# Two-layer transformer block with differential attention, masked attention and gated convolution

A Trainium2 kernel in Tile, and a series of changes to it. Each change is traced through the code, then its result is given.

The kernel runs two layers over 256 tokens of width 2048; each layer projects the activations, runs four differential and eight masked attention heads and a gated causal convolution, projects the joined result, and adds a scaled residual before a layer norm. Every weight group is loaded into a "raw" tile and split into a rounded part and a remainder in the tags "hi" and "lo", and TensorE sums three products per term in the two-bank "acc" PSUM tiles. The `Stream` object `st` decides when groups are loaded and split: `pump` works ahead within `N_HI` slots, `get` splits on demand, and `done` drops a group. Head, convolution and set-up steps wait in `ticks` and are issued between the matmuls of the projections. Semaphores and slot waits are generated from the tile accesses, so the order of the code and the number of slots per tag decide what can run.

## The inputs

The reference program's inputs, by name, type and shape:

~~~text
x: float32 [1, 256, 2048]
w_in: float32 [2, 2048, 7680]
diff_lambda: float32 [2, 4, 64]
diff_head_gain: float32 [2, 128]
conv_dw: float32 [2, 31, 512]
conv_b: float32 [2, 512]
conv_ln_g: float32 [2, 512]
conv_ln_b: float32 [2, 512]
conv_pw: float32 [2, 512, 512]
w_out: float32 [2, 2048, 2048]
ln_g: float32 [2, 2048]
ln_b: float32 [2, 2048]
rel_bias: float32 [32, 12]
~~~

## The kernel

This version passes the check below.

~~~python
import math
from collections import deque
from contextlib import ExitStack
import concourse.bass as bass
import concourse.tile as tile
from concourse import mybir
from concourse._compat import with_exitstack
F32 = mybir.dt.float32
F32R = mybir.dt.float32r
AF = mybir.ActivationFunctionType
OP = mybir.AluOpType
AX = mybir.AxisListType
D = 2048
S = 256
DEPTH = 2
KT = D // 128
AH, BH = 4, 8
HD = 128
CW = 31
DC = 512
D_IN = 7680
NH = AH + BH
NB = 32
EPS = 1e-5
ALPHA = (2 * DEPTH) ** 0.25
LAM_INIT = [0.8 - 0.6 * math.exp(-0.3 * i) for i in range(DEPTH)]
OFF = dict(aq=0, ak=512, av=1024, ag=1536, bq=2048, bk=3072, bv=4096, bg=5120, cu=6144, cglu=6656, cg=7168)
NEG = -1e30
NREV = 384
N_RAW = 5
N_HI = 6
N_U4 = 9
SLACK = 1
N_WARM = 12
@with_exitstack
def kernel_body(
    ctx: ExitStack,
    tc: tile.TileContext,
    x: bass.AP,
    xt: bass.AP,
    w_in: bass.AP,
    w_out: bass.AP,
    conv_pw: bass.AP,
    chan: bass.AP,
    diff_lambda: bass.AP,
    ln_g: bass.AP,
    ln_b: bass.AP,
    rel_bias: bass.AP,
    onehot: bass.AP,
    rowmask: bass.AP,
    ident_in: bass.AP,
    out: bass.AP,
):
    nc = tc.nc
    const = ctx.enter_context(tc.tile_pool(name="const", bufs=1))
    wp = ctx.enter_context(tc.tile_pool(name="wp", bufs=1))
    big = ctx.enter_context(tc.tile_pool(name="big", bufs=1))
    work = ctx.enter_context(tc.tile_pool(name="work", bufs=1))
    dram = ctx.enter_context(tc.tile_pool(name="dram", bufs=1, space=bass.MemoryType.DRAM))
    psum = ctx.enter_context(tc.tile_pool(name="psum", bufs=1, space=bass.MemoryType.PSUM))
    ctx.enter_context(tc.manual_schedule())
    def acc_tile():
        return psum.tile([128, 4, 256], F32, tag="acc", name="acc", bufs=2)
    def aux_tile():
        return psum.tile([128, 512], F32, tag="aux", name="aux", bufs=4)
    def u4(name, dt=F32):
        return work.tile([128, 1024], dt, tag="u4", name=name, bufs=N_U4)
    def v4(t, n):
        return t.rearrange("p (a b) -> p a b", a=n)
    xx = big.tile([128, KT, 2, S], F32R, name="xx")
    xh, xl = xx[:, :, 0, :], xx[:, :, 1, :]
    yh = big.tile([128, KT, S], F32R, name="yh")
    yl = big.tile([128, KT, S], F32R, name="yl")
    bias = big.tile([128, NH, S], F32, name="bias")
    hpad = big.tile([128, 4, CW - 1 + S], F32, name="hpad")
    x_mid = dram.tile([S, D], F32, name="x_mid")
    rev_d = dram.tile([NH, NREV], F32, name="rev_d")
    ident = const.tile([128, 128], F32, name="ident")
    ones = const.tile([128, 128], F32, name="ones")
    chp = const.tile([128, DEPTH, 4 * (CW + 3) + 1], F32, name="chp")
    gain = const.tile([128, DEPTH], F32, name="gain")
    cwh = const.tile([128, DEPTH, 4 * CW], F32, name="cwh")
    lam = const.tile([128, DEPTH], F32, name="lam")
    mhalf = const.tile([128, 2], F32, name="mhalf")
    epst = const.tile([128, 1], F32, name="epst")
    groups = []
    class Stream:
        def __init__(self):
            self.nd = self.ns = self.rel = 0
            self.raw, self.hi, self.lo = {}, {}, {}
        def pump(self, slack=SLACK, limit=None):
            n = 0
            while self.ns < len(groups) and self.ns < self.rel + N_HI - slack:
                if limit is not None and n >= limit:
                    break
                self.dma(self.ns + 1)
                self.split()
                n += 1
            self.dma(self.ns + N_RAW - 1)
        def dma(self, upto):
            while self.nd < min(upto, len(groups)):
                src, shp = groups[self.nd]
                t = self.raw[self.nd] = wp.tile([128] + shp, F32, tag="raw", name="wraw", bufs=N_RAW)
                nc.sync.dma_start(out=t, in_=src)
                self.nd += 1
        def dma_part(self, g, i, eng):
            src, shp = groups[g]
            if i == 0:
                self.raw[g] = wp.tile([128] + shp, F32, tag="raw", name="wraw", bufs=N_RAW)
            eng.dma_start(out=self.raw[g][:, i], in_=src[:, i])
            self.nd = g + i
        def tiles(self, g):
            shp = groups[g][1]
            self.hi[g] = wp.tile([128] + shp, F32R, tag="hi", name="whi", bufs=N_HI)
            self.lo[g] = wp.tile([128] + shp, F32R, tag="lo", name="wlo", bufs=N_HI)
        def split_part(self, g, i):
            if i == 0:
                self.tiles(g)
            r, h, l = self.raw[g][:, i], self.hi[g][:, i], self.lo[g][:, i]
            nc.scalar.copy(h, r)
            if i == 1:
                self.raw.pop(g)
                self.ns = g + 1
            return lambda: nc.vector.tensor_tensor(l, r, h.bitcast(F32), OP.subtract)
        def split(self):
            g = self.ns
            r = self.raw.pop(g)
            self.tiles(g)
            h, l = self.hi[g], self.lo[g]
            nc.scalar.copy(h, r)
            nc.vector.tensor_tensor(l, r, h.bitcast(F32), OP.subtract)
            self.ns += 1
        def get(self, g):
            while self.ns <= g:
                self.dma(self.ns + 1)
                self.split()
            return self.hi[g], self.lo[g]
        def done(self, g):
            self.hi.pop(g)
            self.lo.pop(g)
            self.rel = g + 1
    st = Stream()
    def add_groups(src, c0, ncols, korder, kper):
        ids = []
        for i in range(0, len(korder), kper):
            k0 = korder[i]
            ap = src[k0 * 128:(k0 + kper) * 128, c0:c0 + ncols].rearrange("(k p) c -> p k c", p=128)
            ids.append(len(groups))
            groups.append((ap, [kper, ncols]))
        return ids
    KALL = list(range(KT))
    KOUT0 = [0, 1, 2, 3, 12, 13, 14, 15, 4, 5, 6, 7, 8, 9, 10, 11]
    plan = []
    for l in range(DEPTH):
        p = {}
        w = w_in[l]
        if l == 0:
            p["av"] = add_groups(w, OFF["av"], 512, KALL, 2)
        else:
            p["av0"] = add_groups(w, OFF["av"], 256, KALL, 4)
            p["av1"] = add_groups(w, OFF["av"] + 256, 256, KALL, 4)
        for c, o in (("cglu", 0), ("cu", 0), ("ag", 0), ("aq", 0), ("ak", 0),
                     ("bv", 0), ("bg", 0), ("bq", 0), ("bk", 0),
                     ("bv", 512), ("bg", 512), ("bq", 512), ("bk", 512), ("cg", 0)):
            if c == "bv":
                p[c, o // 512] = add_groups(w, OFF[c] + o, 512, KALL, 2)
            else:
                p[c, o // 512] = [add_groups(w, OFF[c] + o + 256 * j, 256, KALL, 4) for j in range(2)]
        p["pw"] = add_groups(conv_pw[l], 0, 512, list(range(4)), 2)
        for n in range(3):
            p["o", n] = add_groups(w_out[l], n * 512, 512, KOUT0 if n == 0 else KALL, 2)
        p["o3a"] = add_groups(w_out[l], 1536, 256, KALL, 4)
        p["o3b"] = add_groups(w_out[l], 1792, 256, KALL, 4)
        plan.append(p)
    ticks = deque()
    def tick():
        if ticks:
            for f in ticks.popleft():
                f()
    def at(i, f):
        while len(ticks) <= i:
            ticks.append([])
        ticks[i].append(f)
    def flush():
        while ticks:
            tick()
    def mm3(o, ah, al, bh, bl, start, stop, skip=False):
        nc.tensor.matmul(out=o, lhsT=ah, rhs=bh, start=start, stop=False, skip_group_check=skip)
        nc.tensor.matmul(out=o, lhsT=ah, rhs=bl, start=False, stop=False, skip_group_check=skip)
        nc.tensor.matmul(out=o, lhsT=al, rhs=bh, start=False, stop=stop, skip_group_check=skip)
    def half_w(ids, m2, nk=KT):
        acc = acc_tile().rearrange("p (b i) s -> p b i s", b=2)
        kper = nk // len(ids)
        for i, g in enumerate(ids):
            wh, wl = st.get(g)
            steps = [(kk, b) for kk in range(kper) for b in range(2)]
            for kk, b in steps:
                nc.tensor.matmul(out=acc[:, b], lhsT=wh[:, kk, b * 128:(b + 1) * 128], rhs=m2[:, i * kper + kk],
                                 start=i == kk == 0, stop=False, skip_group_check=True)
            tick()
            for kk, b in steps:
                nc.tensor.matmul(out=acc[:, b, 1], lhsT=wl[:, kk, b * 128:(b + 1) * 128],
                                 rhs=m2[:, i * kper + kk, 0], start=False,
                                 stop=i == len(ids) - 1 and kk == kper - 1, skip_group_check=True)
            st.done(g)
            tick()
            st.pump()
        return acc
    def chunk_w(ids, mh, ml, nk=KT):
        acc = acc_tile()
        k = 0
        for g in ids:
            wh, wl = st.get(g)
            for kk in range(nk // len(ids)):
                for b in range(4):
                    cs = slice(b * 128, (b + 1) * 128)
                    mm3(acc[:, b, :], wh[:, kk, cs], wl[:, kk, cs], mh[:, k, :], ml[:, k, :],
                        k == 0 and b % 2 == 0, k == nk - 1, skip=True)
                k += 1
                tick()
            st.done(g)
            st.pump()
        return acc
    def chunk_x(ids, mh, ml, korder, n=512, late=0):
        acc = acc_tile().rearrange("p (t a) b -> p t (a b)", t=2)
        i = 0
        for g in ids:
            wh, wl = st.get(g)
            for kk in range(KT // len(ids)):
                k = korder[i]
                if i < late:
                    for a, b in ((mh, wh), (ml, wh), (mh, wl)):
                        for t in range(2):
                            nc.tensor.matmul(out=acc[:, t, 0:n], lhsT=a[:, k, t * 128:(t + 1) * 128],
                                             rhs=b[:, kk, :], start=i == 0 and a is mh and b is wh, stop=False)
                else:
                    for t in range(2):
                        ts = slice(t * 128, (t + 1) * 128)
                        mm3(acc[:, t, 0:n], mh[:, k, ts], ml[:, k, ts], wh[:, kk, :], wl[:, kk, :],
                            i == 0, i == KT - 1)
                i += 1
                tick()
            st.done(g)
            st.pump()
        return acc
    def half_steps(ids, mh, ml, t, o, gi):
        ts = slice(t * 128, (t + 1) * 128)
        wh, wl = st.get(ids[gi])
        for i, (m, w) in enumerate(((mh, wh), (mh, wl), (ml, wh))):
            for kk in range(4):
                nc.tensor.matmul(out=o, lhsT=m[:, gi * 4 + kk, ts], rhs=w[:, kk, :],
                                 start=(gi == 0 and i == 0 and kk == 0), stop=(gi == 3 and i == 2 and kk == 3))
    def stage_y(kt, y):
        nc.scalar.copy(yh[:, kt, :], y)
        nc.vector.tensor_tensor(yl[:, kt, :], y, yh[:, kt, :].bitcast(F32), OP.subtract)
    def ytile():
        return work.tile([128, S], F32, tag="y", name="y", bufs=2)
    def b_head(h, q, k, v, g, t0):
        j = h % 4
        d = {}
        bh = AH + h
        def s0():
            p = d["ps"] = aux_tile()
            nc.tensor.matmul(out=p[:, 0:128], lhsT=q[:, j, 0:128], rhs=k[:, j, 0:128], start=True, stop=True)
            nc.tensor.matmul(out=p[:, 128:384], lhsT=q[:, j, 128:256], rhs=k[:, j, :], start=True, stop=True)
        def s1():
            s = d["s"] = work.tile([128, 768], F32, tag="s", name="s", bufs=3)
            m = d["m"] = work.tile([128, 16], F32, tag="st", name="st", bufs=4)
            p = d.pop("ps")
            nc.vector.tensor_tensor_reduce(s[:, 0:128], p[:, 0:128], bias[:, bh, 128:256], 1.0, -3e38,
                                           OP.add, OP.max, m[:, 0:1])
            nc.vector.tensor_tensor_reduce(s[:, 128:384], p[:, 128:384], bias[:, bh, :], 1.0, -3e38,
                                           OP.add, OP.max, m[:, 1:2])
            nc.vector.tensor_scalar(m[:, 2:4], m[:, 0:2], -1.0, None, OP.mult)
        def s2():
            s, m = d["s"], d["m"]
            nc.scalar.activation(s[:, 0:128], s[:, 0:128], AF.Exp, bias=m[:, 2:3], accum_out=m[:, 4:5])
            nc.scalar.activation(s[:, 128:384], s[:, 128:384], AF.Exp, bias=m[:, 3:4], accum_out=m[:, 5:6])
        def s3():
            s, m = d["s"], d["m"]
            nc.vector.reciprocal(m[:, 6:8], m[:, 4:6])
            nc.vector.tensor_scalar(s[:, 0:128], s[:, 0:128], m[:, 6:7], None, OP.mult)
            nc.vector.tensor_scalar(s[:, 128:384], s[:, 128:384], m[:, 7:8], None, OP.mult)
        def s4():
            s = d.pop("s")
            p = d["pt"] = aux_tile()
            for i in range(3):
                nc.tensor.transpose(p[:, i * 128:(i + 1) * 128], s[:, i * 128:(i + 1) * 128], ident)
        def s5():
            pt = d["pts"] = work.tile([128, 384], F32, tag="pt", name="pt", bufs=2)
            nc.scalar.copy(pt, d.pop("pt")[:, 0:384])
        def s6():
            pt = d.pop("pts")
            o = d["o"] = aux_tile()
            hs = slice(j * 128, (j + 1) * 128)
            nc.tensor.matmul(out=o[:, 0:256], lhsT=v[:, 0, hs], rhs=pt[:, 0:256], start=True, stop=False)
            nc.tensor.matmul(out=o[:, 128:256], lhsT=v[:, 1, hs], rhs=pt[:, 256:384], start=False, stop=True)
        def s7():
            y = d["y"] = ytile()
            nc.vector.scalar_tensor_tensor(y, d.pop("o")[:, 0:256], 0.5, g[:, j, :], OP.mult, OP.mult)
        def s8():
            stage_y(4 + h, d.pop("y"))
        for i, f in zip((0, 1, 3, 4, 6, 7, 9, 10, 12), (s0, s1, s2, s3, s4, s5, s6, s7, s8)):
            at(t0 + i, f)
    def a_head(l, h, q, k, v, g, t0):
        d = {}
        def s0():
            d["p"] = [aux_tile(), aux_tile()]
            for o, ts, n in ((0, slice(0, 128), 128), (128, slice(128, 256), 256)):
                for c in range(2):
                    cs = slice(64 * c, 64 * c + 64)
                    nc.tensor.matmul(out=d["p"][c][:, o:o + n], lhsT=q[cs, h, ts], rhs=k[cs, h, 0:n],
                                     start=True, stop=True)
        def s1():
            s = d["s"] = work.tile([128, 768], F32, tag="s", name="s", bufs=3)
            m = d["m"] = work.tile([128, 32], F32, tag="sa", name="sa", bufs=3)
            for c in range(2):
                nc.vector.tensor_tensor_reduce(s[:, c * 128:(c + 1) * 128], d["p"][c][:, 0:128],
                                               bias[:, h, 128:256], 1.0, -3e38, OP.add, OP.max, m[:, c:c + 1])
        def s2():
            s, m = d["s"], d["m"]
            p = d.pop("p")
            for c in range(2):
                nc.vector.tensor_tensor_reduce(s[:, 256 + c * 256:512 + c * 256], p[c][:, 128:384],
                                               bias[:, h, :], 1.0, -3e38, OP.add, OP.max, m[:, 2 + c:3 + c])
            nc.vector.tensor_scalar(m[:, 4:8], m[:, 0:4], -1.0, None, OP.mult)
        def ex(c):
            s, m = d["s"], d["m"]
            sl = slice(c * 128, (c + 1) * 128) if c < 2 else slice((c - 1) * 256, c * 256)
            nc.scalar.activation(s[:, sl], s[:, sl], AF.Exp, bias=m[:, 4 + c:5 + c], accum_out=m[:, 8 + c:9 + c])
        def s3():
            ex(0)
            ex(1)
        def s4():
            ex(2)
            ex(3)
        def s5():
            s, m = d["s"], d["m"]
            nc.vector.reciprocal(m[:, 12:16], m[:, 8:12])
            nc.vector.tensor_scalar(m[:, 16:20], m[:, 12:16], lam[:, l:l + 1], None, OP.mult)
            nc.vector.tensor_scalar(s[:, 128:256], s[:, 128:256], m[:, 17:18], None, OP.mult)
            nc.vector.tensor_scalar(s[:, 512:768], s[:, 512:768], m[:, 19:20], None, OP.mult)
        def s6():
            s, m = d["s"], d["m"]
            nc.vector.scalar_tensor_tensor(s[:, 0:128], s[:, 0:128], m[:, 12:13], s[:, 128:256],
                                           OP.mult, OP.subtract)
            nc.vector.scalar_tensor_tensor(s[:, 256:512], s[:, 256:512], m[:, 14:15], s[:, 512:768],
                                           OP.mult, OP.subtract)
        def s7():
            s = d.pop("s")
            p = d["pt"] = aux_tile()
            for i, o in enumerate((0, 256, 384)):
                nc.tensor.transpose(p[:, i * 128:(i + 1) * 128], s[:, o:o + 128], ident)
        def s8():
            pt = d["pts"] = work.tile([128, 384], F32, tag="pt", name="pt", bufs=2)
            nc.scalar.copy(pt, d.pop("pt")[:, 0:384])
        def s9():
            pt = d.pop("pts")
            o = d["o"] = aux_tile()
            hs = slice(h * 128, (h + 1) * 128)
            nc.tensor.matmul(out=o[:, 0:128], lhsT=pt[:, 0:128], rhs=v[:, 0, hs], start=True, stop=True)
            nc.tensor.matmul(out=o[:, 128:256], lhsT=pt[:, 128:256], rhs=v[:, 0, hs], start=True, stop=False)
            nc.tensor.matmul(out=o[:, 128:256], lhsT=pt[:, 256:384], rhs=v[:, 1, hs], start=False, stop=True)
        def s10():
            m, o = d["m"], d["o"]
            y = d["y"] = ytile()
            for t in range(2):
                nc.scalar.activation(y[:, t * 128:(t + 1) * 128], o[:, t * 128:(t + 1) * 128], AF.Square,
                                     accum_out=m[:, 20 + t:21 + t])
            nc.vector.tensor_scalar(m[:, 22:24], m[:, 20:22], 1.0 / HD, EPS, OP.mult, OP.add)
            nc.gpsimd.tensor_tensor(m[:, 24:26], m[:, 22:24], mhalf[:, 0:2], OP.pow)
        def s11():
            m, o, y = d["m"], d.pop("o"), d["y"]
            for t in range(2):
                nc.scalar.activation(y[:, t * 128:(t + 1) * 128], o[:, t * 128:(t + 1) * 128], AF.Copy,
                                     scale=m[:, 24 + t:25 + t])
        def s12():
            y = d.pop("y")
            p = d["yt"] = aux_tile()
            for t in range(2):
                nc.tensor.transpose(p[:, t * 128:(t + 1) * 128], y[:, t * 128:(t + 1) * 128], ident)
        def s13():
            y = d["y"] = ytile()
            nc.vector.scalar_tensor_tensor(y, d.pop("yt")[:, 0:256], gain[:, l:l + 1], g[:, h, :],
                                           OP.mult, OP.mult)
        def s14():
            stage_y(h, d.pop("y"))
        for i, f in zip((0, 1, 2, 4, 5, 7, 8, 10, 11, 13, 14, 16, 18, 19, 20),
                        (s0, s1, s2, s3, s4, s5, s6, s7, s8, s9, s10, s11, s12, s13, s14)):
            at(t0 + i, f)
    def whole(z, acc, scale=None):
        if scale is None:
            nc.scalar.copy(z, acc[:, :, 1])
            nc.vector.tensor_tensor(z, acc[:, :, 0], z, OP.add)
        else:
            nc.scalar.activation(z, acc[:, :, 1], AF.Copy, scale=scale)
            nc.vector.scalar_tensor_tensor(z, acc[:, :, 0], scale, z, OP.mult, OP.add)
    def gate(ids, m2, name):
        tv = v4(u4(name), 4)
        for j in range(2):
            z = tv[:, 2 * j:2 * j + 2, :]
            whole(z, half_w(ids[j], m2))
            d = {}
            def s0(z=z, d=d):
                d["t"] = work.tile([128, 768], F32, tag="s", name="s", bufs=3)[:, 0:512].rearrange(
                    "p (b s) -> p b s", b=2)
                nc.scalar.activation(d["t"], z, AF.Tanh, scale=0.5)
            def s1(z=z, d=d):
                nc.vector.scalar_tensor_tensor(z, d["t"], 1.0, z, OP.add, OP.mult)
            at(1, s0)
            at(2, s1)
        return tv
    def evac(ids, m2, name, scale=None):
        tv = v4(u4(name), 4)
        for j in range(2):
            whole(tv[:, 2 * j:2 * j + 2, :], half_w(ids[j], m2), scale)
        return tv
    def evac_v(acc, name):
        t = v4(u4(name), 2)
        nc.scalar.copy(t, acc)
        return t
    def conv_start(l, P):
        tg = v4(u4("tg"), 4)
        for j in range(2):
            z = tg[:, 2 * j:2 * j + 2, :]
            whole(z, half_w(P["cglu", 0][j], xx))
            nc.scalar.activation(z, z, AF.Tanh, scale=0.5)
        for j in range(2):
            z = hpad[:, 2 * j:2 * j + 2, CW - 1:]
            whole(z, half_w(P["cu", 0][j], xx))
            nc.vector.scalar_tensor_tensor(z, tg[:, 2 * j:2 * j + 2, :], 1.0, z, OP.add, OP.mult)
    def conv_taps(l, d):
        fs = []
        d["acc"] = v4(u4("cacc"), 4)
        def tap(b, j):
            a = d["acc"][:, b, :]
            h = hpad[:, b, j:j + S]
            w = cwh[:, l, b * CW + j:b * CW + j + 1]
            if j == 0:
                nc.vector.tensor_scalar(a, h, w, chp[:, l, 4 * CW + b:4 * CW + b + 1], OP.mult, OP.add)
            else:
                nc.vector.scalar_tensor_tensor(a, h, w, a, OP.mult, OP.add)
        for b in range(4):
            for j in range(CW):
                fs.append(lambda b=b, j=j: tap(b, j))
        return fs
    def conv_tail(l, d, t0):
        def s0():
            cs = d["cs"] = ytile()
            nc.vector.tensor_reduce(cs, d["acc"].rearrange("p b t -> p t b"), axis=AX.X, op=OP.add)
        def s1():
            p = d["mu"] = aux_tile()
            nc.tensor.matmul(out=p[:, 0:256], lhsT=ones, rhs=d.pop("cs"), start=True, stop=True)
        def s2():
            a = d["acc"]
            nc.vector.tensor_tensor(a, a, d.pop("mu")[:, None, 0:256].to_broadcast([128, 4, S]), OP.subtract)
        def s3():
            t = d["sq"] = v4(u4("csq"), 4)
            nc.scalar.activation(t, d["acc"], AF.Square)
        def s4():
            cs = d["cs"] = ytile()
            nc.vector.tensor_reduce(cs, d.pop("sq").rearrange("p b t -> p t b"), axis=AX.X, op=OP.add)
        def s5():
            p = d["var"] = aux_tile()
            cs = d.pop("cs")
            for t in range(2):
                nc.tensor.matmul(out=p[:, t:t + 1], lhsT=cs[:, t * 128:(t + 1) * 128], rhs=ones[:, 0:1],
                                 start=True, stop=True)
        def s6():
            m = d["m"] = work.tile([128, 16], F32, tag="st", name="st", bufs=4)
            nc.vector.tensor_scalar(m[:, 0:2], d.pop("var")[:, 0:2], EPS, None, OP.add)
            nc.gpsimd.tensor_tensor(m[:, 2:4], m[:, 0:2], mhalf, OP.pow)
        def s7a():
            p = d["r"] = aux_tile()
            m = d.pop("m")
            for t in range(2):
                nc.tensor.transpose(p[:, t * 128:(t + 1) * 128], m[:, 2 + t:3 + t].to_broadcast([128, 128]), ident)
        def s7():
            a = d["acc"]
            nc.vector.tensor_tensor(a, a, d.pop("r")[:, None, 0:256].to_broadcast([128, 4, S]), OP.mult)
        def s8():
            a = d["acc"]
            o = 4 * CW
            for b in range(4):
                nc.scalar.activation(a[:, b, :], a[:, b, :], AF.Identity, scale=chp[:, l, o + 4 + b:o + 5 + b],
                                     bias=chp[:, l, o + 8 + b:o + 9 + b])
        def s9():
            t = d["t"] = v4(u4("ct"), 4)
            nc.scalar.activation(t, d["acc"], AF.Tanh, scale=0.5)
        def s10():
            t = d["t"]
            nc.vector.scalar_tensor_tensor(t, t, 1.0, d.pop("acc"), OP.add, OP.mult)
        def s11():
            t = d.pop("t")
            hh = d["hh"] = v4(u4("hh", F32R), 4)
            hl = d["hl"] = v4(u4("hl", F32R), 4)
            nc.scalar.copy(hh, t)
            nc.vector.tensor_tensor(hl, t, hh.bitcast(F32), OP.subtract)
        for i, f in zip((0, 2, 3, 4, 5, 7, 8, 11, 12, 13, 14, 15, 16),
                        (s0, s1, s2, s3, s4, s5, s6, s7a, s7, s8, s9, s10, s11)):
            at(t0 + i, f)
    class Norm:
        def __init__(self, l):
            self.l = l
            self.r, self.gb = [], []
            self.bn = [work.tile([128, 8, 6], F32, tag=f"bn{t}", name="bn", bufs=1) for t in range(2)]
            self.m = [work.tile([128, 8], F32, tag=f"mv{t}", name="mv", bufs=1) for t in range(2)]
            self.src = x if l == 0 else x_mid
        def load(self, n):
            r = v4(u4("rt"), 2)
            self.r.append(r)
            nc.gpsimd.dma_start(out=r, in_=self.src[:, n * 512:(n + 1) * 512].rearrange("(t p) c -> p t c", p=128))
        def load_gb(self):
            for n in range(4):
                t = v4(u4("gb"), 2)
                self.gb.append(t)
                for i, a in enumerate((ln_g, ln_b)):
                    nc.gpsimd.dma_start(out=t[:, i, :], in_=bass.AP(tensor=a.tensor,
                                                                    offset=a.offset + self.l * D + n * 512,
                                                                    ap=[[0, 128], [1, 512]]))
        def add(self, t, h, ps):
            r = self.r[h // 2][:, t, (h % 2) * 256:(h % 2 + 1) * 256]
            nc.vector.scalar_tensor_tensor(r, r, ALPHA, ps, OP.mult, OP.add)
            nc.vector.bn_stats(self.bn[t][:, h, :], r)
        def aggr(self, t):
            m = self.m[t]
            nc.vector.bn_aggr(m[:, 0:2], self.bn[t])
            nc.vector.tensor_scalar(m[:, 2:3], m[:, 1:2], EPS, None, OP.add)
        def rstd(self, t):
            m = self.m[t]
            nc.gpsimd.tensor_tensor(m[:, 3:4], m[:, 2:3], mhalf[:, 0:1], OP.pow)
        def center(self, t, n):
            r = self.r[n][:, t, :]
            nc.vector.scalar_tensor_tensor(r, r, self.m[t][:, 0:1], self.gb[n][:, 0, :], OP.subtract, OP.mult)
        def scale(self, t, n):
            r = self.r[n][:, t, :]
            nc.scalar.activation(r, r, AF.Copy, scale=self.m[t][:, 3:4])
        def shift(self, t, n):
            r = self.r[n][:, t, :]
            nc.gpsimd.tensor_tensor(r, r, self.gb[n][:, 1, :], OP.add)
        def scale_shift(self, t, n):
            r = self.r[n][:, t, :]
            nc.vector.scalar_tensor_tensor(r, r, self.m[t][:, 3:4], self.gb[n][:, 1, :], OP.mult, OP.add)
        def store(self, eng, dst, t, n):
            eng.dma_start(out=dst[t * 128:(t + 1) * 128, n * 512:(n + 1) * 512], in_=self.r[n][:, t, :])
        def spread(self, t):
            m = self.m[t]
            nc.vector.bn_aggr(m[:, 0:2], self.bn[t])
            nc.scalar.activation(m[:, 5:6], m[:, 1:2], AF.Sqrt, bias=epst)
        def invert(self, t):
            m = self.m[t]
            nc.vector.reciprocal(m[:, 3:4], m[:, 5:6])
        def prepare(self):
            nc.scalar.activation(self.m[0][:, 5:6], epst, AF.Sqrt)
            self.gbrow = [stile(), stile()]
            for n in range(2):
                for i, a in enumerate((ln_g, ln_b)):
                    nc.gpsimd.dma_start(out=self.gbrow[n][i:i + 1, 0:512],
                                        in_=bass.AP(tensor=a.tensor, offset=a.offset + self.l * D + n * 512,
                                                    ap=[[0, 1], [1, 512]]))
                r = self.r[n][:, 1, :]
                nc.vector.tensor_tensor(r, r, self.gb[n][:, 0, :], OP.mult)
        def turn(self, t, n):
            p = self.p = getattr(self, "p", {})
            p[t, n] = aux_tile()
            for i in range(4):
                nc.tensor.transpose(p[t, n][:, i * 128:(i + 1) * 128], self.r[n][:, t, i * 128:(i + 1) * 128], ident)
        def split_hi(self, t, n):
            nc.scalar.copy(xh[:, n * 4:(n + 1) * 4, t * 128:(t + 1) * 128], v4(self.p[t, n], 4))
        def split_lo(self, t, n):
            sl = (slice(None), slice(n * 4, (n + 1) * 4), slice(t * 128, (t + 1) * 128))
            nc.vector.tensor_tensor(xl[sl], v4(self.p.pop((t, n)), 4), xh[sl].bitcast(F32), OP.subtract)
    xr = [v4(u4("xr"), 4) for i in range(4)]
    z = work.tile([128, 512], mybir.dt.bfloat16, tag="pt", name="z", bufs=2)
    nc.vector.memset(z, 0.0)
    wps = aux_tile()
    for i in range(N_WARM):
        nc.tensor.matmul(out=wps[:, 0:256], lhsT=z[:, 0:128], rhs=z[:, 0:256], start=True, stop=True)
    xparts = [(i, i + 1) for i in range(4)] + [(2 * i, 2 * i + 2) for i in range(2, 8)]
    for i, (a, b) in enumerate(xparts):
        nc.sync.dma_start(out=xr[a // 4][:, a % 4:a % 4 + b - a, :], in_=xt[:, a:b, :])
        if i < 4:
            st.dma_part(i // 2, i % 2, nc.sync if i else nc.scalar)
        else:
            st.dma(min(i - 1, N_RAW))
    def stile():
        return work.tile([128, 768], F32, tag="s", name="s", bufs=3)
    ohs, rm, dl = stile(), stile(), stile()
    nd = DEPTH * 4 * 64
    def load_small():
        nc.sync.dma_start(out=ohs[0:NB, 0:NREV], in_=onehot)
        nc.sync.dma_start(out=ohs[0:NB, NREV:NREV + NH], in_=rel_bias)
        nc.sync.dma_start(out=rm[0:NH, 0:NREV], in_=rowmask)
        nc.sync.dma_start(out=ident, in_=ident_in[0])
        nc.sync.dma_start(out=dl[:, 0:nd], in_=bass.AP(tensor=diff_lambda.tensor, offset=diff_lambda.offset,
                                                       ap=[[0, 128], [1, nd]]))
        nc.sync.dma_start(out=chp, in_=chan)
    nc.gpsimd.memset(ones, 1.0 / DC)
    nc.gpsimd.memset(mhalf, -0.5)
    nc.gpsimd.memset(epst, EPS)
    nc.gpsimd.memset(hpad[:, :, 0:CW - 1], 0.0)
    for i, (a, b) in enumerate(xparts):
        xs = xr[a // 4][:, a % 4:a % 4 + b - a, :]
        nc.scalar.copy(xh[:, a:b, :], xs)
        low = st.split_part(i // 2, i % 2) if i < 4 else None
        nc.vector.tensor_tensor(xl[:, a:b, :], xs, xh[:, a:b, :].bitcast(F32), OP.subtract)
        if low:
            low()
        else:
            st.pump(limit=1)
    st.pump()
    flips = []
    def setup_bias():
        p = aux_tile()
        nc.tensor.matmul(out=p[0:NH, 0:NREV], lhsT=ohs[0:NB, NREV:NREV + NH], rhs=ohs[0:NB, 0:NREV],
                         start=True, stop=True)
        r2 = stile()
        nc.vector.tensor_tensor(r2[0:NH, NREV - 1::-1], p[0:NH, 0:NREV], rm[0:NH, 0:NREV], OP.add)
        nc.gpsimd.dma_start(out=rev_d, in_=r2[0:NH, 0:NREV])
        for i in range(3):
            t = v4(u4("flip"), 4)
            flips.append(t)
            nc.gpsimd.dma_start(out=t, in_=bass.AP(tensor=rev_d.tensor, offset=rev_d.offset + 4 * i * NREV + 1,
                                                   ap=[[1, 128], [NREV, 4], [1, S]]))
    def setup_turn(i):
        for h in range(4):
            nc.vector.tensor_copy(bias[:, 4 * i + h, :], flips[i][:, h, S - 1::-1])
    def setup_small():
        dv = dl[:, 0:nd].rearrange("p (l a b d) -> p l a b d", l=DEPTH, a=2, b=2)
        pr = ytile()
        nc.vector.tensor_tensor(pr.rearrange("p (l a d) -> p l a d", l=DEPTH, a=2), dv[:, :, :, 0, :],
                                dv[:, :, :, 1, :], OP.mult)
        m = work.tile([128, 16], F32, tag="st", name="st", bufs=4)
        nc.vector.tensor_reduce(m[:, 0:4], pr.rearrange("p (a d) -> p a d", d=64), axis=AX.X, op=OP.add)
        nc.scalar.activation(m[:, 4:8], m[:, 0:4], AF.Exp)
        o = 4 * (CW + 3)
        for l in range(DEPTH):
            nc.vector.tensor_tensor(m[:, 8 + l:9 + l], m[:, 4 + 2 * l:5 + 2 * l], m[:, 5 + 2 * l:6 + 2 * l],
                                    OP.subtract)
            nc.vector.tensor_scalar(lam[:, l:l + 1], m[:, 8 + l:9 + l], LAM_INIT[l], None, OP.add)
            nc.vector.tensor_scalar(gain[:, l:l + 1], chp[:, l, o:o + 1], 1.0 - LAM_INIT[l], 0.5,
                                    OP.mult, OP.mult)
            nc.vector.tensor_scalar(cwh[:, l, :], chp[:, l, 0:4 * CW], 0.5, None, OP.mult)
    at(9, load_small)
    at(18, setup_bias)
    at(21, setup_small)
    for i in range(3):
        at(31 + 4 * i, lambda i=i: setup_turn(i))
    def enter(N, step):
        def norm(t, *ns):
            for n in ns:
                N.scale(t, n)
                N.shift(t, n)
        def split(t, n):
            N.split_hi(t, n)
            N.split_lo(t, n)
        N.aggr(0)
        N.rstd(0)
        N.center(0, 0)
        N.center(0, 1)
        st.pump(slack=0, limit=1)
        norm(0, 0, 1)
        N.center(0, 2)
        N.center(0, 3)
        norm(0, 2)
        N.turn(0, 0)
        N.split_hi(0, 0)
        norm(0, 3)
        N.turn(0, 1)
        N.split_hi(0, 1)
        N.add(1, 7, N.o3[1])
        N.split_lo(0, 0)
        N.split_lo(0, 1)
        N.aggr(1)
        N.rstd(1)
        step(0, 0)
        N.turn(0, 2)
        N.center(1, 0)
        norm(1, 0)
        split(0, 2)
        N.center(1, 1)
        st.pump(slack=0, limit=1)
        step(0, 1)
        N.turn(0, 3)
        norm(1, 1)
        split(0, 3)
        N.center(1, 2)
        N.center(1, 3)
        norm(1, 2, 3)
        step(0, 2)
        N.turn(1, 0)
        split(1, 0)
        step(0, 3)
        for gi in range(4):
            if gi < 3:
                N.turn(1, gi + 1)
                split(1, gi + 1)
            if gi == 0:
                st.pump(slack=0, limit=1)
            step(1, gi)
    def finish(N, ps):
        N.spread(0)
        N.center(0, 0)
        N.center(0, 1)
        N.invert(0)
        N.center(0, 2)
        N.center(0, 3)
        for n in range(3):
            N.scale(0, n)
            N.shift(0, n)
            N.store(nc.sync, out, 0, n)
        N.scale_shift(0, 3)
        N.store(nc.sync, out, 0, 3)
        p = [aux_tile() for n in range(2)]
        for n in range(2):
            nc.tensor.matmul(out=p[n], lhsT=ident, rhs=N.r[n][:, 1, :], start=True, stop=False)
        N.add(1, 7, ps)
        N.spread(1)
        m = N.m[1]
        nc.vector.tensor_scalar(m[:, 4:5], m[:, 0:1], -1.0, None, OP.mult)
        q = aux_tile()
        nc.tensor.transpose(q[0:2, 0:128], m[:, 4:6], ident)
        qs = ytile()
        nc.scalar.copy(qs[0:2, 0:128], q[0:2, 0:128])
        for n in range(2):
            nc.tensor.matmul(out=p[n], lhsT=qs[0:2, 0:128], rhs=N.gbrow[n][0:2, 0:512], start=False, stop=True)
        N.center(1, 2)
        N.invert(1)
        N.scale_shift(1, 2)
        N.center(1, 3)
        N.scale_shift(1, 3)
        for n in range(2):
            nc.scalar.activation(N.r[n][:, 1, :], p[n], AF.Copy, scale=m[:, 3:4])
        for n in (2, 0, 3, 1):
            N.store(nc.sync, out, 1, n)
    prev = None
    for l in range(DEPTH):
        P = plan[l]
        if l == 0:
            av = evac_v(chunk_x(P["av"], xh, xl, KALL, late=4), "av")
        else:
            avt = v4(u4("av"), 2)
            ot = {}
            def step(t, gi):
                if gi == 0:
                    ot[t] = acc_tile()[:, 0, :]
                half_steps(P["av0"], xh, xl, t, ot[t], gi)
                if t:
                    st.done(P["av0"][gi])
                    st.pump()
                if gi == 3:
                    nc.scalar.copy(avt[:, t, 0:256], ot[t])
            enter(prev, step)
            for t in range(2):
                for n in range(4):
                    prev.store(nc.gpsimd, x_mid, t, n)
            acc = chunk_x(P["av1"], xh, xl, KALL, 256)
            nc.scalar.copy(avt[:, :, 256:512], acc[:, :, 0:256])
            av = avt
        conv_start(l, P)
        cd = {}
        taps = conv_taps(l, cd)
        flush()
        i = 0
        for f in taps[:48]:
            at(i, f)
            i += 1
        for j, f in enumerate(taps[48:]):
            at(48 + int(j * 116 / 76), f)
        conv_tail(l, cd, 166)
        ag = gate(P["ag", 0], xx, "ag")
        aq = evac(P["aq", 0], xx, "aq", 1.0 / 8.0)
        ak = evac(P["ak", 0], xx, "ak")
        for h in range(AH):
            a_head(l, h, aq, ak, av, ag, 1 + 15 * h)
        sB = float(HD) ** -0.5
        for c in range(2):
            bv = evac_v(chunk_x(P["bv", c], xh, xl, KALL), "bv")
            bg = gate(P["bg", c], xx, "bg")
            bq = evac(P["bq", c], xx, "bq", sB)
            bk = evac(P["bk", c], xx, "bk")
            for h in range(4):
                b_head(4 * c + h, bq, bk, bv, bg, 1 + (15 if c == 0 else 6) * h)
        cg = gate(P["cg", 0], xx, "cg")
        acc = chunk_w(P["pw"], cd["hh"], cd["hl"], nk=4)
        for b in range(4):
            y = ytile()
            nc.vector.scalar_tensor_tensor(y, acc[:, b, :], 0.25, cg[:, b, :], OP.mult, OP.mult)
            stage_y(12 + b, y)
        N = Norm(l)
        for n in range(3):
            N.load(n)
            acc = chunk_x(P["o", n], yh, yl, KOUT0 if n == 0 else KALL)
            if n == 0:
                flush()
            for h in range(2):
                for t in range(2):
                    N.add(t, 2 * n + h, acc[:, t, h * 256:(h + 1) * 256])
        N.load(3)
        N.load_gb()
        acc = chunk_x(P["o3a"], yh, yl, KALL, 256)
        for t in range(2):
            N.add(t, 6, acc[:, t, 0:256])
        if l == DEPTH - 1:
            N.prepare()
        o3 = [acc_tile()[:, 0, :], None]
        for gi in range(4):
            half_steps(P["o3b"], yh, yl, 0, o3[0], gi)
        st.pump(slack=0)
        N.add(0, 7, o3[0])
        o3[1] = acc_tile()[:, 0, :]
        for gi in range(4):
            half_steps(P["o3b"], yh, yl, 1, o3[1], gi)
            st.done(P["o3b"][gi])
        if l < DEPTH - 1:
            prev = N
            N.o3 = o3
        else:
            finish(N, o3[1])
def _bucket(d):
    import numpy as np
    df = np.maximum(d, 1).astype(np.float32)
    large = 16 + (np.log(df / np.float32(16)) / np.float32(math.log(2048 / 16)) * np.float32(16)).astype(np.int32)
    return np.where(d < 16, d, np.minimum(large, NB - 1))
def _shape_consts():
    import numpy as np
    dist = 255 - np.arange(NREV)
    ok = dist >= 0
    dc = np.clip(dist, 0, 255)
    oh = np.zeros((NB, NREV), np.float32)
    oh[_bucket(dc)[ok], np.arange(NREV)[ok]] = 1.0
    cnt = (dc <= 128).astype(np.int64) + (dc % 4 == 0) + (dc % 16 == 0)
    rows = np.zeros((NH, NREV), np.float32)
    rows[:AH] = np.where(ok, 0.0, NEG)
    rows[AH:] = np.where(ok & (cnt > 0), np.log(np.maximum(cnt, 1)), NEG)
    return oh, rows, np.stack([np.eye(128), np.eye(128)[::-1]]).astype(np.float32)
def kernel(**inputs):
    import numpy as _np
    import concourse.bacc as _bacc
    import concourse.tile as _tile
    from concourse import mybir as _mybir
    from concourse.bass_utils import run_bass_kernel_spmd as _run
    a = {k: _np.ascontiguousarray(v) for k, v in inputs.items()}
    x = a["x"].reshape(S, D)
    xt = _np.ascontiguousarray(x.T.reshape(KT, 128, S).transpose(1, 0, 2))
    def chans(v):
        return v.reshape(DEPTH, 4, 128).transpose(2, 0, 1)
    dw = a["conv_dw"].reshape(DEPTH, CW, 4, 128).transpose(3, 0, 2, 1).reshape(128, DEPTH, 4 * CW)
    chan = _np.concatenate([dw, chans(a["conv_b"]), chans(a["conv_ln_g"]), chans(a["conv_ln_b"]),
                            a["diff_head_gain"].T.reshape(128, DEPTH, 1)], axis=2)
    oh, rows, eye = _shape_consts()
    feed = dict(x=x, xt=xt, w_in=a["w_in"], w_out=a["w_out"], conv_pw=a["conv_pw"], chan=chan,
                diff_lambda=a["diff_lambda"], ln_g=a["ln_g"], ln_b=a["ln_b"], rel_bias=a["rel_bias"],
                onehot=oh, rowmask=rows, ident=eye)
    nc = _bacc.Bacc("TRN2", target_bir_lowering=False, num_devices=1)
    arrays, args = {}, []
    for name, v in feed.items():
        v = _np.ascontiguousarray(v)
        arrays[f"in_{name}_dram"] = v
        args.append(nc.dram_tensor(f"in_{name}_dram", v.shape, _mybir.dt.from_np(v.dtype), kind="ExternalInput").ap())
    args.append(nc.dram_tensor("out_0_dram", (S, D), F32, kind="ExternalOutput").ap())
    with _tile.TileContext(nc) as tc:
        kernel_body(tc, *args)
    r = _run(nc, [arrays], core_ids=[0])
    return r.results[0]["out_0_dram"].reshape(1, S, D)
~~~

## The check

Each version is built for the chip and then run in the instruction-level simulator with its race detector on. The run must end, and the outputs must be finite and agree with the reference within bounds. A version can fail by a data race (a PSUM bank conflict among them), a semaphore race, a deadlock, NaN or inf, wrong values, a read of memory that it has not written, or a refusal by the build. The simulator fills memory that was never written with NaN and refuses most reads of bytes that still belong to an earlier tile. Tile gives a tile its slot at its first write; tiles of one tag take their slots in the order in which the code first writes them, while other ready work may be reordered; a deadlock over slots is found when the kernel is built.

## Change 1, to the kernel above

~~~diff
--- before.py
+++ after.py
@@ -86,11 +86,11 @@
     groups = []
     class Stream:
         def __init__(self):
-            self.nd = self.ns = self.rel = 0
-            self.raw, self.hi, self.lo = {}, {}, {}
+            self.nd = self.ns = 0
+            self.raw, self.hi, self.lo, self.home = {}, {}, {}, {}
         def pump(self, slack=SLACK, limit=None):
             n = 0
-            while self.ns < len(groups) and self.ns < self.rel + N_HI - slack:
+            while self.ns < len(groups) and (self.ns in self.home or self.used() < N_HI - slack):
                 if limit is not None and n >= limit:
                     break
                 self.dma(self.ns + 1)
@@ -109,8 +109,13 @@
                 self.raw[g] = wp.tile([128] + shp, F32, tag="raw", name="wraw", bufs=N_RAW)
             eng.dma_start(out=self.raw[g][:, i], in_=src[:, i])
             self.nd = g + i
+        def used(self):
+            return sum(g not in self.home for g in self.hi)
         def tiles(self, g):
             shp = groups[g][1]
+            if g in self.home:
+                self.hi[g], self.lo[g] = self.home[g]
+                return
             self.hi[g] = wp.tile([128] + shp, F32R, tag="hi", name="whi", bufs=N_HI)
             self.lo[g] = wp.tile([128] + shp, F32R, tag="lo", name="wlo", bufs=N_HI)
         def split_part(self, g, i):
@@ -138,7 +143,6 @@
         def done(self, g):
             self.hi.pop(g)
             self.lo.pop(g)
-            self.rel = g + 1
     st = Stream()
     def add_groups(src, c0, ncols, korder, kper):
         ids = []
@@ -169,9 +173,16 @@
         p["pw"] = add_groups(conv_pw[l], 0, 512, list(range(4)), 2)
         for n in range(3):
             p["o", n] = add_groups(w_out[l], n * 512, 512, KOUT0 if n == 0 else KALL, 2)
-        p["o3a"] = add_groups(w_out[l], 1536, 256, KALL, 4)
-        p["o3b"] = add_groups(w_out[l], 1792, 256, KALL, 4)
+        if l < DEPTH - 1:
+            p["o3a"] = add_groups(w_out[l], 1536, 256, KALL, 4)
+            p["o3b"] = add_groups(w_out[l], 1792, 256, KALL, 4)
+        else:
+            p["o3"] = add_groups(w_out[l], 1536, 512, KALL, 2)
         plan.append(p)
+    flat = xx.rearrange("p k i s -> p (k i s)")
+    for i, g in enumerate(plan[-1]["o3"][:4]):
+        st.home[g] = [flat[:, (2 * i + j) * 1024:(2 * i + j + 1) * 1024].rearrange("p (k c) -> p k c", k=2)
+                      for j in range(2)]
     ticks = deque()
     def tick():
         if ticks:
@@ -250,6 +261,14 @@
             for kk in range(4):
                 nc.tensor.matmul(out=o, lhsT=m[:, gi * 4 + kk, ts], rhs=w[:, kk, :],
                                  start=(gi == 0 and i == 0 and kk == 0), stop=(gi == 3 and i == 2 and kk == 3))
+    def o_steps(g, t, o, cols):
+        ts = slice(t * 128, (t + 1) * 128)
+        k0 = 2 * (g - plan[-1]["o3"][0])
+        wh, wl = st.get(g)
+        for i, (m, w) in enumerate(((yh, wh), (yh, wl), (yl, wh))):
+            for kk in range(2):
+                nc.tensor.matmul(out=o, lhsT=m[:, k0 + kk, ts], rhs=w[:, kk, cols], start=k0 + kk + i == 0,
+                                 stop=k0 + kk == KT - 1 and i == 2)
     def stage_y(kt, y):
         nc.scalar.copy(yh[:, kt, :], y)
         nc.vector.tensor_tensor(yl[:, kt, :], y, yh[:, kt, :].bitcast(F32), OP.subtract)
@@ -698,19 +717,20 @@
             if gi == 0:
                 st.pump(slack=0, limit=1)
             step(1, gi)
+    def finish_first(N):
+        N.spread(0)
+        for n in range(4):
+            N.center(0, n)
+            if n == 0:
+                N.invert(0)
+        for n in range(4):
+            if n % 2:
+                N.scale_shift(0, n)
+            else:
+                N.scale(0, n)
+                N.shift(0, n)
+            N.store(nc.sync, out, 0, n)
     def finish(N, ps):
-        N.spread(0)
-        N.center(0, 0)
-        N.center(0, 1)
-        N.invert(0)
-        N.center(0, 2)
-        N.center(0, 3)
-        for n in range(3):
-            N.scale(0, n)
-            N.shift(0, n)
-            N.store(nc.sync, out, 0, n)
-        N.scale_shift(0, 3)
-        N.store(nc.sync, out, 0, 3)
         p = [aux_tile() for n in range(2)]
         for n in range(2):
             nc.tensor.matmul(out=p[n], lhsT=ident, rhs=N.r[n][:, 1, :], start=True, stop=False)
@@ -798,11 +818,26 @@
                     N.add(t, 2 * n + h, acc[:, t, h * 256:(h + 1) * 256])
         N.load(3)
         N.load_gb()
+        if l == DEPTH - 1:
+            o = acc_tile().rearrange("p (t a) b -> p t (a b)", t=2)
+            for g in P["o3"]:
+                o_steps(g, 0, o[:, 0, :], slice(0, 512))
+                st.pump()
+            for h in range(2):
+                N.add(0, 6 + h, o[:, 0, h * 256:(h + 1) * 256])
+            finish_first(N)
+            for h in range(2):
+                o = acc_tile()[:, 0, :]
+                for g in P["o3"]:
+                    o_steps(g, 1, o, slice(h * 256, (h + 1) * 256))
+                if h == 0:
+                    N.add(1, 6, o)
+                    N.prepare()
+            finish(N, o)
+            break
         acc = chunk_x(P["o3a"], yh, yl, KALL, 256)
         for t in range(2):
             N.add(t, 6, acc[:, t, 0:256])
-        if l == DEPTH - 1:
-            N.prepare()
         o3 = [acc_tile()[:, 0, :], None]
         for gi in range(4):
             half_steps(P["o3b"], yh, yl, 0, o3[0], gi)
@@ -812,11 +847,8 @@
         for gi in range(4):
             half_steps(P["o3b"], yh, yl, 1, o3[1], gi)
             st.done(P["o3b"][gi])
-        if l < DEPTH - 1:
-            prev = N
-            N.o3 = o3
-        else:
-            finish(N, o3[1])
+        prev = N
+        N.o3 = o3
 def _bucket(d):
     import numpy as np
     df = np.maximum(d, 1).astype(np.float32)
~~~

The last layer's final 512 output columns become eight "o3" groups, four kept in `xx` through `st.home`, and each token half is finished separately. Two things are to be checked: whether every read of `xx` as activations precedes in the code the first split into a home, and whether the groups outside `st.home`, held without `done`, fit in the `N_HI` slots of "hi" and "lo".

The last layer's final use of `xx` as activations is `gate(P["cg", 0], xx, "cg")`. After it come two "pw" groups, which multiply `cd["hh"]` and `cd["hl"]`, and 24 groups of `p["o", n]`, which multiply `yh` and `yl`. `pump`, called here with its default slack, splits non-home groups only while `used()` is below 5, so `ns` arrives at `P["o3"][0]` after `done` of the third group of `P["o", 2]`, with that list's last five groups held. The four home splits follow in that call. They write eight slices of 1024 elements, exactly the 16 · 2 · 256 = 8192 of `xx`, and every activation read stands earlier in the code.

The next four calls of `done` each free one slot for `P["o3"][4]` to `[7]`. After the fifth, `used()` is 4 of 6 with all eight groups kept. The passes over token half 1 call `st.get(g)` with `ns` beyond every group, so they take no slot and return the same views. `finish_first(N)` stores rows 0 to 127 and `finish(N, o)` rows 128 to 255.

Verdict: it passes the check.

Result: the version passed the check.

## Change 2, on top of change 1

This one passes the check and is taken as given; a later change starts from it.

~~~diff
--- before.py
+++ after.py
@@ -819,6 +819,11 @@
         N.load(3)
         N.load_gb()
         if l == DEPTH - 1:
+            flat = xx.rearrange("p k i s -> p (k i s)")
+            for i, g in enumerate(P["o3"][:4]):
+                st.home[g] = [flat[:, (2 * i + j) * 1024:(2 * i + j + 1) * 1024].rearrange("p (k c) -> p k c", k=2)
+                              for j in range(2)]
+        if l == DEPTH - 1:
             o = acc_tile().rearrange("p (t a) b -> p t (a b)", t=2)
             for g in P["o3"]:
                 o_steps(g, 0, o[:, 0, :], slice(0, 512))
~~~

## Change 3, on top of change 2

~~~diff
--- before.py
+++ after.py
@@ -179,10 +179,6 @@
         else:
             p["o3"] = add_groups(w_out[l], 1536, 512, KALL, 2)
         plan.append(p)
-    flat = xx.rearrange("p k i s -> p (k i s)")
-    for i, g in enumerate(plan[-1]["o3"][:4]):
-        st.home[g] = [flat[:, (2 * i + j) * 1024:(2 * i + j + 1) * 1024].rearrange("p (k c) -> p k c", k=2)
-                      for j in range(2)]
     ticks = deque()
     def tick():
         if ticks:
~~~

The assignment of `st.home` that follows the plan is removed, leaving the one after `N.load_gb()` in the last layer. Two things are to be checked: whether `used()` counts every group holding a "hi" and "lo" slot when some are split before that assignment, and whether all eight "o3" groups can be held at once in `xx` and the `N_HI` slots.

`st.home` is empty until the last layer has run `N.load_gb()`. Before that, while the groups of `P["o", 2]` are consumed, its last five calls of `done` let `pump` split `P["o3"][0]` to `[4]`, each into new tiles of the tags "hi" and "lo". The assignment then names `[0]` to `[3]` as home groups. From there `used()` skips them and returns 1, while five of six slots are taken.

The views of `xx` are handed out only in `tiles`, which has already run for those four, so all eight groups need slots. After `o_steps` of `[0]` for token half 0, `pump` finds 1 below 5: `[5]` takes the sixth slot, and `nc.scalar.copy(h, r)` for `[6]` needs a seventh. Each held group is last read by `o_steps(g, 1, ...)` in the pass with `h` 1. That pass writes a third "acc" tile, and the two "acc" slots belong to half 0 and to the pass with `h` 0. Both are freed by `N.add` reading sums that contain `[6]`. The copy for `[6]` therefore waits on products of `[6]`.

Verdict: it deadlocks.

Result: the version deadlocked.

~~~text
DeadlockException: Deadlock detected!
Tile whi_8235 (needed by I-8237, InstTensorCopy from kernel.py::135) is waiting for a slot of tag 'hi' of pool 'wp' (bufs=6); all of that tag's slots are held by whi_8126, whi_8144, whi_8162, whi_8180, whi_8198, whi_8231.
If the tiles on a line above must be live at the same time, raise bufs= for their tag or give some of them another tag.
  line 895, in kernel: with _tile.TileContext(nc) as tc:
~~~

## Change 4, on top of change 1

~~~diff
--- before.py
+++ after.py
@@ -179,10 +179,6 @@
         else:
             p["o3"] = add_groups(w_out[l], 1536, 512, KALL, 2)
         plan.append(p)
-    flat = xx.rearrange("p k i s -> p (k i s)")
-    for i, g in enumerate(plan[-1]["o3"][:4]):
-        st.home[g] = [flat[:, (2 * i + j) * 1024:(2 * i + j + 1) * 1024].rearrange("p (k c) -> p k c", k=2)
-                      for j in range(2)]
     ticks = deque()
     def tick():
         if ticks:
~~~

The assignment that places the first four "o3" groups in slices of `xx` is removed, so `st.home` stays empty. Two things are to be checked: whether the eight "o3" groups, held without `done` across both token halves, fit in the `N_HI` slots of "hi" and "lo", and whether `pump` and `get` agree on when a new slot may be taken.

With `st.home` empty, `tiles` gives every "o3" group new tiles of the tags "hi" and "lo", and `done` is not called on them, since both token halves read all eight. The last five calls of `done` on `P["o", 2]` let `pump` split `P["o3"][0]` to `[4]`, so five of six slots are held when `o_steps` begins. Eight groups are to be held in six slots.

`pump` tests `self.used() < N_HI - slack`, 5 below 5, and stops. `get` has no such test: `while self.ns <= g` splits at once. In the pass over token half 0, `get` gives `[5]` the sixth slot, and the `nc.scalar.copy(h, r)` for `[6]` needs a seventh. Each of the six holders is last read by `o_steps(g, 1, ...)` in the pass with `h` 1. That pass writes a third "acc" tile; the two "acc" slots belong to half 0 and to the pass with `h` 0, and each is freed only when `N.add` has read a sum that includes `[6]`. The copy for `[6]` waits for a slot that can be freed only after products of `[6]`.

Verdict: it deadlocks.

Result: the version deadlocked.

~~~text
DeadlockException: Deadlock detected!
Tile whi_8265 (needed by I-8267, InstTensorCopy from kernel.py::135) is waiting for a slot of tag 'hi' of pool 'wp' (bufs=6); all of that tag's slots are held by whi_8126, whi_8144, whi_8162, whi_8180, whi_8198, whi_8255.
If the tiles on a line above must be live at the same time, raise bufs= for their tag or give some of them another tag.
  line 890, in kernel: with _tile.TileContext(nc) as tc:
~~~
